# A change to a kernel

A Trainium2 kernel in Tile. Each change is traced through the code before it is run; then its result is given, and at the end why.

## The inputs

From the reference program:

~~~python
D_MODEL = 1024
BATCH = 1
SEQ = 2048
DEPTH = 1
DEC_BATCH = 8
DEC_SEQ = 8
PAST_LEN = 4096
PAGE_SIZE = 128
HEAD_DIM = 64
ATT_HEADS = (D_MODEL // 2) // HEAD_DIM
ATT_KV_HEADS = ATT_HEADS // 4
ATT_GROUP = ATT_HEADS // ATT_KV_HEADS
WINDOW = 128
ATT_BLOCK = WINDOW
ROPE_THETA = 10000.0
GLA_HEADS = 4
GLA_DK = (D_MODEL // 4) // GLA_HEADS
GLA_DV = (D_MODEL // 2) // GLA_HEADS
GLA_RANK = 16
GLA_GATE_TEMP = 16.0
GLA_CHUNK = 16
D_FF = 4 * D_MODEL
ATT_WIDTH = ATT_HEADS * HEAD_DIM
KV_WIDTH = ATT_KV_HEADS * HEAD_DIM
GLA_KW = GLA_HEADS * GLA_DK
GLA_VW = GLA_HEADS * GLA_DV
MIX_WIDTH = ATT_WIDTH + GLA_VW
IN_WIDTH = ATT_WIDTH + 2 * KV_WIDTH + 2 * GLA_KW + 2 * GLA_VW + GLA_RANK
EPS = 1e-6
kernel_name = "hymba_swa_sink_gla_sandwich_step"
_drawn_inputs = setup_inputs
def setup_inputs(seed: int = 0) -> dict:
    key = jax.random.key(seed)
    ks = jax.random.split(key, 20)
    nrm = jax.random.normal
    f32 = jnp.float32
    return {
        "x_prompt": nrm(ks[0], (BATCH, SEQ, D_MODEL), f32),
        "x_sample": nrm(ks[1], (DEC_BATCH, DEC_SEQ, D_MODEL), f32),
        "cache_k": nrm(ks[2], (DEPTH, DEC_BATCH, WINDOW, ATT_KV_HEADS, HEAD_DIM), f32),
        "cache_v": nrm(ks[3], (DEPTH, DEC_BATCH, WINDOW, ATT_KV_HEADS, HEAD_DIM), f32),
        "state_gla": nrm(ks[4], (DEPTH, DEC_BATCH, GLA_HEADS, GLA_DK, GLA_DV), f32),
        "w_in": nrm(ks[5], (DEPTH, D_MODEL, IN_WIDTH), f32) * D_MODEL ** -0.5,
        "w_gk2": nrm(ks[6], (DEPTH, GLA_RANK, GLA_KW), f32) * GLA_RANK ** -0.5,
        "b_gk": 0.02 * nrm(ks[7], (DEPTH, GLA_KW), f32),
        "g_gla": 1.0 + 0.05 * nrm(ks[8], (DEPTH, GLA_DV), f32),
        "sinks": 0.5 * nrm(ks[9], (DEPTH, ATT_HEADS), f32),
        "w_out": nrm(ks[10], (DEPTH, MIX_WIDTH, D_MODEL), f32) * MIX_WIDTH ** -0.5,
        "g_mix_pre": 1.0 + 0.05 * nrm(ks[11], (DEPTH, D_MODEL), f32),
        "g_mix_post": 1.0 + 0.05 * nrm(ks[12], (DEPTH, D_MODEL), f32),
        "g_ffn_pre": 1.0 + 0.05 * nrm(ks[13], (DEPTH, D_MODEL), f32),
        "g_ffn_post": 1.0 + 0.05 * nrm(ks[14], (DEPTH, D_MODEL), f32),
        "w_up": nrm(ks[15], (DEPTH, D_MODEL, D_FF), f32) * D_MODEL ** -0.5,
        "w_down": nrm(ks[16], (DEPTH, D_FF, D_MODEL), f32) * D_FF ** -0.5,
    }
def setup_inputs(seed=0):
    import zlib
    import numpy as np
    out = dict(_drawn_inputs(seed))
    spreads = {}
    factors = {'b_gk': 6.329, 'sinks': 8.0}
    for name, (base, spread) in spreads.items():
        noise = np.random.default_rng([zlib.crc32(name.encode()), seed]).standard_normal(out[name].shape)
        drawn = base * np.exp(spread * noise) if base else spread * noise
        out[name] = jnp.asarray(drawn.astype(out[name].dtype))
    for name, factor in factors.items():
        out[name] = (out[name] * factor).astype(out[name].dtype)
    return out
~~~

## The kernel

This version passes the check below. Parts that the changes do not touch are left out, as marked.

~~~python
# ... lines 1 to 5 stand in the diff
import concourse.tile as tile
from concourse import mybir
from concourse.masks import make_identity
from concourse._compat import with_exitstack
F32 = mybir.dt.float32
F32R = mybir.dt.float32r
U8 = mybir.dt.uint8
# ... lines 13 to 15 left out
PSUM = bass.MemoryType.PSUM
DRAM = bass.MemoryType.DRAM
P = 128
D = 1024
KT = D // P
T = 2048
NB = T // P
DB, DT = 8, 8
NS = DB * DT
W = 128
HD = 64
# ... lines 27 to 30 left out
NTILE = NB + 1
A_W = 768
A_N = 384
# ... lines 34 to 36 left out
LEVELS = (1, 2, 4, 8, 16, 32, 64)
NL = len(LEVELS)
S_LEVELS = (4, 2, 1)
SL = len(S_LEVELS)
FC = 256
# ... lines 42 to 50 left out
G_EARLY, G_LATE = (3, 0), (1, 2)
A_FILL = ((11, 2, 0), (10, 0, 2), (10, 0, 0), (12, 1, 0))
A_LEAD, A_SPLIT, A_PL_FIRST = 14, (2, 1, 0, 0), ()
A_PLAN = [(name, (int(at[0]), at[1])) for name, at in dict(
    first="1B", hi1="3B", x1="1B", lo1="0A", x0="0C", rest="3A", lo0="3A", junk="2A", turn="1A", rstd="1A", vl="3B"
).items()]
G_FIRST = (0, 1)
G_NEXT = (NB, *range(2, NB))
# ... lines 59 to 64 stand in the diff
def _level_tables(n, seg, levels):
    p = np.arange(n)
    k, t = p[:, None], p[None, :]
    same = (k // seg) == (t // seg)
    cols, masks = [], []
    for b in levels:
        start = t // (2 * b) * (2 * b)
        right = (t % (2 * b)) >= b
        cols.append(np.where(right, (k >= start + b) & (k <= t), (k > t) & (k < start + b)))
        mask = ((k // (2 * b)) == (t // (2 * b))) & ((k % (2 * b)) < b)
        masks.append(mask[:, right[0]])
    cols.append(same & (k <= t))
# ... lines 77 to 92 left out
    _, suf, msk = _level_tables(P, P, LEVELS)
# ... lines 94 to 113 left out
def f32(ap):
    return ap.bitcast(F32)
class InOrder:
    def __init__(self, tc, engine):
        self.tc, self.engine, self.last = tc, engine, None
    def __getattr__(self, name):
        call = getattr(self.engine, name)
        def queued(*a, **k):
            ins = call(*a, **k)
            if self.last is not None:
                how = mybir.DependencyInfo(mybir.DependencyClass.NoSync, mybir.DependencyReason.DATA)
                self.tc.add_manual_dep(ins.ins, self.last, how, reason="in order")
# ... lines 126 to 129 left out
def hybrid_step_kernel(ctx: ExitStack, tc: tile.TileContext, I, O):
# ... lines 131 to 146 left out
    te, ac, dv = (InOrder(tc, engine) for engine in (nc.tensor, nc.scalar, nc.vector))
# ... lines 148 to 150 left out
        return ps.tile(shape, F32, tag=kind, name=name, bufs=1 if kind in "de" else 2)
# ... lines 152 to 156 left out
    cpool = ctx.enter_context(tc.tile_pool(name="cpool", bufs=1))
# ... lines 158 to 170 left out
    rstd_all = cpool.tile([P, NTILE], F32, name="rstd_all")
    def bcast(pool, src, n, name):
        t = pool.tile([P, n], F32, name=name)
        nc.sync.dma_start(t, src.partition_broadcast(P))
        return t
# ... lines 176 to 184 left out
    def split_copy(hi, lo, src, vector=nc.vector):
        nc.scalar.activation(hi, src, AF.Copy)
        vector.tensor_tensor(lo, src, f32(hi), op=ALU.subtract)
    def split_gained(wh, wl, raw, k):
        g = gcol[:, k : k + 1]
        ac.activation(wh, raw, AF.Copy, scale=g)
        dv.scalar_tensor_tensor(wl, raw, g, f32(wh), op0=ALU.mult, op1=ALU.subtract)
    def load_raw(stg, k, c0, n, name, tag="w_raw", bufs=2):
        raw = stg.tile([P, n], F32, tag=tag, name=f"{name}_raw{k}", bufs=bufs)
        nc.sync.dma_start(raw, w_in[k * P : (k + 1) * P, c0 : c0 + n])
        return raw
    def three(ps, lh, ll, rh, rl, first, last, engine=nc.tensor):
        engine.matmul(ps, lh, rh, start=first, stop=False)
        engine.matmul(ps, lh, rl, start=False, stop=False)
        engine.matmul(ps, ll, rh, start=False, stop=last)
    gcol = cpool.tile([P, KT], F32, name="gcol")
    with nc.allow_non_contiguous_dma(reason="a column of gains"):
        nc.sync.dma_start(gcol, I["g_mix_pre"][0].rearrange("(k p) -> p k", p=P))
    gw = {}
    def g_width(c):
        return G_AT[c + 1] - G_AT[c]
# ... lines 206 to 212 left out
    def split_gw(c, k, raw):
        hi, lo = (t[:, k, : g_width(c)] for t in gw[c][1:])
# ... lines 215 to 219 left out
        nc.gpsimd.tensor_tensor(lo, raw, f32(hi), op=ALU.subtract)
# ... lines 221 to 228 left out
    kp = open_pool("consts")
    sp = open_pool("a_s")
    sp.tile([P, 8], F32, name="a_edge")
    gxTs, ropes, xs_in, xTs, proj, qks, rots, heads, vals = {}, {}, {}, {}, {}, {}, {}, {}, {}
# ... lines 233 to 247 left out
        pt = bank([P, 4, P], kind, f"xT_{i}_{h}")
        for k in range(4):
            te.transpose(pt[:, k, :n], xs_in[i][:n, (h * 4 + k) * P : (h * 4 + k + 1) * P], ident[:n, :n])
        hi, lo = (t[:, kk, :n] for t in xTs[i])
# ... lines 252 to 272 left out
        cc = slice(c * A_N, (c + 1) * A_N)
# ... lines 274 to 281 left out
        ac.activation(out, src, AF.Copy, scale=rstd_all[: rows(i), i : i + 1])
    def take_first(i):
        n = rows(i)
        qks[i] = sp.tile([P, 10, HD], F32, tag="qk", name=f"qk_{i}", bufs=2)
# ... lines 286 to 304 left out
        rs = rstd_all[:n, i : i + 1]
        return lambda: dv.scalar_tensor_tensor(vl, vps, rs, f32(vh), op0=ALU.mult, op1=ALU.subtract)
    def rotate(i, engine=nc.gpsimd):
        n = rows(i)
        qk, rope = qks.pop(i), ropes.pop(i)
# ... lines 310 to 329 left out
    half_of = slice(HD), slice(HD, P)
    def heads_T(i):
# ... lines 332 to 363 left out
        def lo(r):
# ... lines 365 to 379 left out
    def unit(i, r, jj, mo):
        nkt = min(i + 1, 2)
        nk = nkt * P
        rr = half_of[r]
# ... lines 384 to 427 left out
        both, hi, lo = ([v[:, r, u] for v in vs] for u in (slice(2), 0, 1))
        both = [v.rearrange("p u d -> p (u d)") for v in both]
# ... lines 430 to 449 left out
    def sample_unit(c, r, cached, kcs, mo):
        yield
        qs, kns = heads[NB]
        rr = slice(r * HD, (r + 1) * HD)
# ... lines 454 to 462 left out
        for b4 in range(4):
            b = c * 4 + b4
            lq = qs[rr, b].rearrange("p j t -> p (j t)")
            o_ = slice(b4 * 32, b4 * 32 + 32)
# ... lines 467 to 479 left out
        ac.activation(s, s, AF.Exp, bias=neg, accum_out=den)
# ... lines 481 to 485 left out
        pt = bank([P, 2, P], "c", f"spt_{r}_{c}")
# ... lines 487 to 495 left out
        for b4 in range(4):
            o_ = slice(b4 * 32, b4 * 32 + 32)
# ... lines 498 to 511 left out
    gps, projected = {}, set()
    def projecting(i, xT, chunks, act=nc.scalar):
        n = rows(i)
        for c in chunks:
# ... lines 516 to 518 left out
            for k in range(KT):
                for u, (x, w) in enumerate(products):
                    te.matmul(
                        p_[:, : g_width(c)], x[:, k, :], w[:, k, : g_width(c)],
                        start=k + u == 0, stop=k == KT - 1 and u == len(products) - 1,
                    )
                    yield
            if i not in gps:
                gps[i] = gp_pool.tile([P, G_W], F32, tag="gp", name=f"gp_{i}", bufs=2)
# ... lines 528 to 538 stand in the diff
    def load_cache(name, c):
        t = sp.tile([P, 4, P], F32, tag=f"cache_{name}", name=f"c{name}_{c}", bufs=1)
        nc.sync.dma_start(t, I[f"cache_{name}"][0, c * 4 : c * 4 + 4].rearrange("b w h d -> w b (h d)"))
        return t
    def load_consts():
        raw = [gp_pool.tile([P, G_W], F32, tag="gp", name=f"c_raw{u}", bufs=2) for u in range(2)]
        nc.sync.dma_start(raw[0][:, :P], I["c_suf"])
        nc.sync.dma_start(raw[1][:, : I["c_rest"].shape[1]], I["c_rest"])
        suf = kp.tile([P, P], F32R, name="c_suf")
        nc.vector.tensor_copy(suf, raw[0][:, :P])
        at = [0]
        def part(n, shape, dtype):
            t = kp.tile([n, *shape], dtype, name=f"c_{at[0]}")
            w = int(np.prod(shape))
            src = raw[1][:n, at[0] : at[0] + w]
            nc.vector.tensor_copy(t.rearrange("p a b -> p (a b)") if len(shape) > 1 else t, src)
            at[0] += w
            return t
        msk = part(P, [NL, P // 2], U8)
        slev = part(NS, [(SL + 1) * NS], F32R)
        ssuf = part(NS, [NS], F32R)
        smsk = part(NS, [SL, NS // 2], U8)
        onehot = part(NS, [DB], F32)
        dmsk = kp.tile([P, P], U8, name="dmsk")
        nc.vector.tensor_copy(dmsk, ident)
# ... lines 564 to 570 stand in the diff
    sinkp = sp.tile([P, 2], F32, name="sinkp")
    def run(products, n=None):
        deque(products if n is None else islice(products, n), 0)
    def start():
# ... lines 575 to 579 left out
        def split(c, k):
            cc = slice(c * A_N, (c + 1) * A_N)
            split_gained(wh[:, k, cc], wl[:, k, cc], raws[c, k], k)
# ... lines 583 to 596 left out
        second = [project(i, 1, "b") for i in range(2)]
# ... lines 598 to 624 left out
        with nc.allow_non_contiguous_dma(reason="a few sinks"):
# ... lines 626 to 645 left out
        for left in heads_T(0).values():
# ... lines 647 to 649 left out
        te.matmul(pj, sel, sinkj, start=True, stop=True)
# ... lines 651 to 653 left out
        for _ in range(min(n, len(weights))):
# ... lines 655 to 658 left out
    early, late = (deque((c, k) for c in cs for k in range(KT)) for cs in (G_EARLY, G_LATE))
# ... lines 660 to 674 left out
    now, ahead, behind = next(queue), next(queue), iter(())
# ... lines 676 to 678 left out
    for i in range(NB):
# ... lines 680 to 691 left out
        if i == 4:
            wgk, suf, msk, slev, ssuf, smsk, dmsk, onehot, ggla = load_consts()
# ... lines 694 to 711 left out
        for u in range(4):
# ... lines 713 to 716 left out
            later = next(queue)
# ... lines 718 to 737 left out
            behind, now, ahead = now, ahead, later
    for left in todo.values():
# ... lines 740 to 742 left out
    for n in range(4):
        later = next(queue, None)
# ... lines 745 to 754 left out
        if later:
            next(later)
        run(fill, 13)
# ... lines 758 to 760 left out
        if ahead:
            next(ahead)
        next(now)
        behind, now, ahead = now, ahead, later
    next(behind)
    run(fill, 8)
    run(behind)
    store()
    run(fill)
    for name in "kv":
        win = O[f"{name}_win_sample"][0].rearrange("b w h d -> b w (h d)")
        nc.sync.dma_start(win[:, : W - DT], I[f"cache_{name}"][0][:, DT:].rearrange("b w h d -> b w (h d)"))
        nc.sync.dma_start(win[:, W - DT :], new_d[name].rearrange("(b t) d -> b t d", b=DB))
    sp.release()
    sp = open_pool("g_s")
# ... lines 776 to 793 stand in the diff
    x_first = x_place(G_NEXT[0])
    gp_s = sp.tile([P, G_W], F32, name="gp_s")
    s0_place = sp.tile([P, DB, P], F32, name="s0")
    s_dec = sp.tile([P, 2, SL + 1, NS], F32, name="s_dec")
    s_kd = sp.tile([NS, 256], F32, name="s_kd")
    s_xk = sp.tile([P, 2, SL, NS], F32, name="s_xk")
    s_xq = sp.tile([P, 2, SL, 2, NS // 2], F32, name="s_xq")
    s_qd = sp.tile([P, 2, 2, NS], F32, name="s_qd")
    s_at = sp.tile([NS, 4, NS], F32, name="s_at")
    s_oT = sp.tile([P, 4, NS], F32, name="s_oT")
    s_qk = sp.tile([P, 2, 2, NS], F32, name="s_qk")
    s_sg = sp.tile([NS, 512], F32, name="s_sg")
    s_kx = sp.tile([NS, 2, P], F32, name="s_kx")
    nc.vector.memset(s_kx[:32, 0, :], 1.0)
# ... lines 808 to 824 stand in the diff
        te.matmul(z[:n], gt[:17, :n], wgk, start=True, stop=True)
# ... lines 826 to 835 stand in the diff
        gr = gp[:n, 1024:1536]
        t = next(sgs) if n == P else s_sg
        nc.scalar.activation(t[:n], gr, AF.Abs)
        nc.scalar.activation(t[:n], t[:n], AF.Exp, scale=-1.0)
        nc.scalar.activation(t[:n], t[:n], AF.Ln, bias=1.0)
# ... lines 841 to 848 stand in the diff
        for g in range(2):
# ... lines 850 to 863 stand in the diff
        qr = halves(qk[:, :, 1, :], b)[1]
        for r in range(2):
            rr = slice(r * HD, (r + 1) * HD)
            nc.vector.tensor_tensor(
# ... lines 868 to 874 stand in the diff
            nc.scalar.activation(left, al, AF.Exp, scale=1.0 / 16)
        if 2 * b < P:
            nc.vector.tensor_tensor(al, al, br[..., b - 1 :].to_broadcast(list(al.shape)), op=ALU.add)
        nc.vector.tensor_tensor(br, br, bl[..., b - 1 :].to_broadcast(list(br.shape)), op=ALU.add)
    def put_level(at, gm, mk, b, n):
        dst = halves(at, b)[1]
        m = mk.rearrange("p (m b) -> p m b", b=b).unsqueeze(1).to_broadcast([n, 4, n // (2 * b), b])
        return nc.vector.copy_predicated(dst, m, gm.rearrange("p h (m b) -> p h m b", b=b))
    def put_diagonal(i, at, gp, n):
        pr = next(prs)
        nc.vector.scalar_tensor_tensor(pr[:n], gp[:n, 0:256], 0.125, gp[:n, 256:512], op0=ALU.mult, op1=ALU.mult)
        dg = sp.tile([P, 4], F32, tag="dg", name=f"dg_{i}", bufs=2)
        nc.vector.tensor_reduce(dg[:n], pr[:n].rearrange("p (h d) -> p h d", h=4), op=ALU.add, axis=AX.X)
        nc.vector.copy_predicated(
            at, dmsk[:n, :n].unsqueeze(1).to_broadcast([n, 4, n]), dg[:n].unsqueeze(2).to_broadcast([n, 4, n])
        )
    def finish_out(i, og_src, sg, n, kind):
# ... lines 892 to 895 left out
        rs = sp.tile([P, 4], F32, tag="ors", name=f"ors_{i}", bufs=2)
# ... lines 897 to 903 left out
        for _ in range(S_WAIT[1] if i == NB else 1):
            yield 44, True
        pt = bank([P, 4, P], kind, f"ogT_{i}")
        for h in range(4):
            te.transpose(pt[:, h, :n], og[:n, h, :], ident[:n, :n])
        if i == NB - 1:
            hi, lo = late_mix
# ... lines 911 to 916 left out
    def decayed(i, ahead=False):
        assert (i, 3) in projected
        parts = yield from decays(i, gps[i], P, ahead=ahead)
# ... lines 920 to 923 left out
        before, after = next(befores), next(afters)
        nc.vector.tensor_copy(before, tT)
        nc.gpsimd.memset(after, 0.0)
        pre[i] = *parts[1:], before, after
    def gla(i, gp, og=iter(())):
        assert {(i, 0), (i, 1)} <= projected
        lh, ll, before, after = pre.pop(i)
        next(og, None)
        qk = qk_T(i, gp, P)
        dec = next(decs)
        yield G_FILL[0] if i else 24, True
        deque(og, 0)
        kd = next(kds)
        e_ = bank([P, 256], "d", f"es_{i}")
        te.matmul(e_, suf, lh, start=True, stop=False)
# ... lines 939 to 945 stand in the diff
        with tc.issue_after(ex.ins):
# ... lines 947 to 959 stand in the diff
                yield G_GM, l0 < NL - 1
            gm = bank([P, 2, 4, P // 2], "c", f"gm_{i}_{l0}")
# ... lines 962 to 974 stand in the diff
                next(following, None)
            if l0 == NL - 1:
                ds = bank([P, 2, P], "d", f"ds_{i}")
                for h in range(4):
                    te.matmul(
                        ds[half_of[h % 2], h // 2], kd[:, h * HD : (h + 1) * HD], gv[:, h * P : (h + 1) * P],
                        start=True, stop=True,
                    )
            for l in range(l0, min(l0 + 2, NL)):
                if l == NL - 1:
                    for g in range(2):
                        hh = slice(2 * g, 2 * g + 2)
                        nc.scalar.activation(at[:HD, hh, HD:], gm[half_of[g], l - l0, hh], AF.Copy)
# ... lines 988 to 1019 stand in the diff
        state = I["state_gla"][0].rearrange("b (g h) k v -> g (h k) b v", g=2)
# ... lines 1021 to 1026 stand in the diff
        qk = qk_T(i, gp, NS, "b")
        yield
        e_ = bank([P, 2, (SL + 1) * NS], "b", "se")
        for g in range(2):
            te.matmul(e_[:, g], lh[:NS, g * P : (g + 1) * P], slev, start=True, stop=False)
            te.matmul(e_[:, g], ll[:NS, g * P : (g + 1) * P], slev, start=False, stop=True)
        nc.scalar.activation(s_dec.rearrange("p g l t -> p g (l t)"), e_, AF.Exp, scale=1.0 / 16)
        yield
        e_ = bank([P, 256], "b", "ses")
        te.matmul(e_[:NS], ssuf, lh[:NS], start=True, stop=False)
        te.matmul(e_[:NS], ssuf, ll[:NS], start=False, stop=True)
        nc.scalar.activation(s_kd, e_[:NS], AF.Exp, scale=1.0 / 16)
        nc.vector.tensor_tensor(s_kd, s_kd, gp[:NS, 256:512], op=ALU.mult)
        for l, b in enumerate(S_LEVELS):
            leveled(s_xk, s_xq, s_dec, qk, l, b, NS)
        for r in range(2):
            rr = slice(r * HD, (r + 1) * HD)
            nc.vector.tensor_tensor(s_qd[rr, :, r, :], qk[rr, :, 1, :], s_dec[rr, :, SL, :], op=ALU.mult)
        put_diagonal(i, s_at, gp, NS)
        yield
        gm = bank([P, SL, 4, NS // 2], "b", "sgm")
# ... lines 1048 to 1058 left out
        for g in range(2):
# ... lines 1060 to 1066 left out
            for b2 in range(DB // 2):
                for u in range(2):
                    hot = onehot[:, b2 * 2 + u : b2 * 2 + u + 1]
                    nc.vector.tensor_scalar(s_kx[:, u], s_kd[:, g * P : (g + 1) * P], hot, None, op0=ALU.mult)
                yield
                ds = bank([P, 2, P], "b", f"sds_{g}_{b2}")
                for u in range(2):
                    for r, rr in enumerate(half_of):
                        h = 2 * g + r
                        te.matmul(ds[rr, u], s_kx[:, u, rr], gv[:, h * P : (h + 1) * P], start=True, stop=True)
                dst = s0[:, b2 * 2 : b2 * 2 + 2, :]
                nc.vector.tensor_tensor(dst, dst, ds, op=ALU.add)
            nc.sync.dma_start(O["gla_sample"][0, :, 2 * g : 2 * g + 2].rearrange("b h k v -> (h k) b v"), s0)
# ... lines 1080 to 1083 left out
        yield
        ob = bank([P, 4, P], "b", "s_ob")
        for h in range(4):
# ... lines 1087 to 1101 stand in the diff
        p_, c = gw[G_ORDER[0]][0], G_ORDER[0]
        m = p_.tile([P, 3, KT, P], F32R, tag=f"w{c}{(B_ORDER.index(i) + 1) % 2}", name=f"mt_{i}")
        ks = KT // 2 if i == NB - 1 else KT
        nc.sync.dma_start(f32(m[:, 0, :ks, :n]), mix_d[i][:, :ks])
        yield
        if i == NB:
            split_copy(m[:, 1, :, :NS], m[:, 1, :, NS:], f32(m[:, 0, :, :NS]))
            mixes[i] = m[:, 1], None
            return
        split_copy(m[:, 1, :ks, :n], m[:, 2, :ks, :n], f32(m[:, 0, :ks, :n]))
        parts = [[m[:, u, k, :n] for k in range(ks)] for u in (1, 2)]
        if i == NB - 1:
            for t, late in zip(parts, late_mix):
                t.extend(late[:, h, :] for h in range(4))
        mixes[i] = parts
    def out_projecting(te, i, banks, kinds="aabb"):
        if i not in mixes:
            deque(load_mix(i), 0)
        mh, ml = mixes.pop(i)
        for c in range(2):
            p_ = next_bank(kinds, f"out_{i}_{c}")
            cc = slice(c * 512, (c + 1) * 512)
            for k in range(KT):
                if i == NB:
                    products = [(mh[:, k], w) for w in wo[k]]
                else:
                    products = (mh[k], wo[k][0]), (mh[k], wo[k][1]), (ml[k], wo[k][0])
                for u, (x, w) in enumerate(products):
                    te.matmul(p_, x, w[:, cc], start=k + u == 0, stop=k == KT - 1 and u == len(products) - 1)
                    yield
            banks.append(p_)
    def out_proj(i):
        banks = []
        for _ in out_projecting(nc.tensor, i, banks):
            pass
        return banks
    def load_wo(ks, c):
        parts = [gw[c][0].tile([P, 3, D], F32R, tag=f"w{c}{u}", name=f"wo{u}_{c}") for u in range(2)]
        if len(ks) == 2:
            late_mix.extend(t[:, 2, :512].rearrange("p (h t) -> p h t", h=4) for t in parts)
        for n, k in enumerate(ks):
            wo[k] = [t[:, n, :] for t in parts]
            raw = raws[k % 4]
            if k < 4:
                for r in range(2):
                    e0 = r * 256 + k * HD
# ... lines 1148 to 1154 stand in the diff
        for c in range(2):
            scalar.activation(
                junk[:n, c * 512 : (c + 1) * 512], banks[c][:n], AF.Square, accum_out=ssq[:n, c : c + 1]
            )
        vector.tensor_tensor(ssq[:n, 0:1], ssq[:n, 0:1], ssq[:n, 1:2], op=ALU.add)
        rsqrt_mean(edge, ssq[:n, 3:4], ssq[:n, 0:1], n, D, vector=vector)
    def products():
        xT = {G_NEXT[0]: load_T(G_NEXT[0], x_first)}
        for i, after in zip(G_NEXT, (*G_NEXT[1:], None)):
            if after is not None:
                xT[after] = load_T(after, x_place(after))
            loads, later = iter(()), iter(())
            for c, ks in zip(G_ORDER, WO_PARTS):
                for n, _ in enumerate(projecting(i, xT[i], (c,))):
# ... lines 1169 to 1171 left out
                if after is None:
                    if c == G_ORDER[0]:
                        deque(loads, 0)
                        raws.extend(x_place("raw", (P, D), F32))
                        raws.extend((s0_place.rearrange("p b v -> p (b v)"), gp_s[:, :D]))
                    elif c == G_ORDER[1]:
                        loads = chain(first_mixes(), load_wo(ks, c))
                    else:
                        later = chain(later, load_wo(ks, c))
        deque(loads, 0)
        deque(side, 0)
        pair, third = B_ORDER[:2], B_ORDER[2]
        pairs = [(mixes.pop(i), [next_bank("aabb", f"out_{i}_{c}") for c in range(2)]) for i in pair]
# ... lines 1185 to 1192 stand in the diff
                elif k == 7 and banks is pairs[0][1]:
                    deque(loading, 0)
                for c, p_ in enumerate(banks):
                    cc = slice(c * 512, (c + 1) * 512)
                    for u, (x, w) in enumerate(((mh[k], wo[k][0]), (mh[k], wo[k][1]), (ml[k], wo[k][0]))):
                        te.matmul(
                            p_, x, w[:, cc], start=k + u == 0, stop=k == KT - 1 and u == 2, skip_group_check=True
                        )
                        yield
        for i, banks in early:
            mean_square(i, banks, raws[0])
        loading = load_mix(B_ORDER[3])
        next(loading)
        banks = []
        early.append((third, banks))
        for n, _ in enumerate(out_projecting(te, third, banks, "cc")):
            if n == KT * 3:
# ... lines 1210 to 1215 stand in the diff
    gps[NB] = gp_s
    for i in range(NB):
        parts = [gla(i, gps[i], ogs_of.pop(i - 1, iter(())))]
        if i == 0:
            parts = [(n or (12, True) for n in decayed(i)), *parts]
        for n, free in chain.from_iterable(parts):
            deque(islice(fill, n // 2), 0)
            for _ in range(free):
# ... lines 1224 to 1229 stand in the diff
    kp.release()
    gp_pool.release()
    h_pools = {p: open_pool(f"h_{p}") for p in H_EARLY}
    hs_pool = open_pool("h_s")
    H = {}
    def h_place(sb, p):
        H[p] = [h_pools[p].tile([P, KT // 2, BT], F32R, tag=f"h{p}{u}", name=f"H{p}{u}_{sb}", bufs=1) for u in range(2)]
    def open_pools(to, names, label, side="left"):
        to.update({name: open_pool(f"{label}_{name}", side) for name in names})
    def close_pools(pools, names=None):
        for name in list(pools)[::-1] if names is None else names[::-1]:
            pools.pop(name).release()
    for p in H_EARLY:
        h_place(0, p)
    U, R = {}, {}
# ... lines 1245 to 1248 left out
    def t_place(half, shape, name):
        return U["t"].tile(shape, F32, tag=f"t{half}", name=name, bufs=1)
    def sums_place(sb, j):
        sums[sb, j] = U["st1"].tile([P, 7, KT // 2, P], F32, tag="st", name=f"ht_{sb}_{j}", bufs=1)
    sums = {}
    sums_place(0, 0)
    gpost, gpre = (t_place(u, [P, D], name) for u, name in enumerate(("gpost", "gpre")))
    for t, name in ((gpost, "g_mix_post"), (gpre, "g_ffn_pre")):
        nc.sync.dma_start(t, I[name][0].partition_broadcast(P))
    def load_x(i, sync=nc.sync):
        if i == B_ORDER[-1]:
            x = s_first[:, 4:6].rearrange("p a t -> p (a t)")
# ... lines 1261 to 1267 stand in the diff
    def residual(i, banks, scalar=nc.scalar, vector=nc.vector, tensor=nc.tensor, sync=nc.sync, kinds=None):
        n = rows(i)
        at, pair = B_ORDER.index(i), i in B_ORDER[-2:]
        x = res_x.pop(i, None) or load_x(i)[0]
        ssq = ends[at % 2]
        if i == B_ORDER[-1]:
            x1 = s_second[:, 4:6].rearrange("p a t -> p (a t)")
        else:
            x1 = hs_pool.tile([P, D], F32, tag=f"h{at % 2}", name=f"x1_{i}", bufs=1)
        if i == NB:
            banks = [folded(x1[:NS, c * 512 : (c + 1) * 512], p_) for c, p_ in enumerate(banks)]
            junk = x1[NS:]
        else:
            junk = x1
        if at > 1:
            mean_square(i, banks, junk, scalar, vector)
        rs = ssq[:, 3:5]
        yield
        for c in range(2):
            cc = slice(c * 512, (c + 1) * 512)
            vector.scalar_tensor_tensor(
# ... lines 1289 to 1300 stand in the diff
        if pair:
            sums[i] = t_place(0, [P, 2, BT], "ht_last") if second else s_second[:, 2:4]
            order = (1, 0) if second else (0, 1)
        elif i < NB and not second and i:
            sums_place(sb, j)
        for h in range(2):
            kk = slice(h * 4, h * 4 + 4)
            if kinds is None:
                pt = next_bank("cdce", f"xnT_{i}_{h}")
            else:
                pt = bank([P, 512], kinds[h], f"xnT_{i}_{h}")
            pt = pt.rearrange("p (k t) -> p k t", k=4)
            for k in range(4):
                tensor.transpose(pt[:, k, :n], x1[:n, (h * 4 + k) * P : (h * 4 + k + 1) * P], ident[:n, :n])
            if i == NB:
                split_copy(xsT[:, kk, :NS], xsT[:, kk, NS:], pt[:, :, :NS], vector)
                continue
            if pair:
                scalar.activation(sums[i][:, order[h]], pt.rearrange("p k t -> p (k t)"), AF.Copy)
# ... lines 1320 to 1352 left out
        for u, raw in enumerate(h_raws[p]):
# ... lines 1354 to 1357 left out
        for u, raw in enumerate(h_raws.pop(p)):
# ... lines 1359 to 1365 left out
            (hs_pool if other else U["raw"]).tile(
                [P, KT // 2, FC], F32, tag=f"{'h' if other else 'raw'}{c}", name=f"raw{c}_{g}", bufs=1
            )
            for c in range(2)
        ]
        for c, raw in enumerate(raws[g]):
# ... lines 1372 to 1374 left out
        vector.tensor_tensor(lo, src, f32(hi), op=ALU.subtract)
# ... lines 1376 to 1383 left out
    def sums_13(g):
        (a11, a21), (a12, a22) = quarters(g)
        sums[g] = t = U["t13"].tile([P, KT // 2, 2, P], F32, tag="t", name=f"t13_{g}", bufs=1)
        dv.tensor_tensor(t[:, :, 0], a21, a22, op=ALU.add)
        dv.tensor_tensor(t[:, :, 1], a11, a21, op=ALU.subtract)
    def sums_24(g):
        (a11, a21), (a12, a22) = quarters(g)
        t = sums[g]
        dv.tensor_tensor(t[:, :, 0], t[:, :, 0], a11, op=ALU.subtract)
        dv.tensor_tensor(t[:, :, 1], a12, t[:, :, 0], op=ALU.subtract)
    def split_sums(g, n):
        halves_[g, n] = parts = [
            U[f"s{n}{'hl'[u]}"].tile([P, KT // 2, 2, P], F32R, tag="s", name=f"s{n}{u}_{g}", bufs=1) for u in range(2)
        ]
        split_by(ac, dv, *parts, sums[g])
# ... lines 1399 to 1405 stand in the diff
            split_up(0, 1, nc.scalar, nc.vector)
            (a11, a21), (a12, a22) = quarters(0)
            halves_[0, 13] = [
# ... lines 1409 to 1411 left out
            nc.vector.tensor_tensor(a21, a11, a21, op=ALU.subtract)
            for n_, src in enumerate((a22, a21)):
                split_by(nc.scalar, nc.vector, *(t[:, :, n_] for t in halves_[0, 13]), src)
            nc.vector.tensor_tensor(a22, a22, a11, op=ALU.subtract)
            nc.vector.tensor_tensor(a12, a12, a22, op=ALU.subtract)
    res = residual(*early.pop(0), sync=sy)
    run(res, 5)
    if B_ORDER[-1] not in mixes:
        deque(load_mix(B_ORDER[-1]), 0)
    mh, ml = mixes.pop(B_ORDER[-1])
    last_banks = [next_bank("aabb", f"out_{B_ORDER[-1]}_{c}") for c in range(2)]
    for k in range(KT):
        for c in range(2):
            for u, (x, w) in enumerate(((mh[k], wo[k][0]), (mh[k], wo[k][1]), (ml[k], wo[k][0]))):
# ... lines 1426 to 1450 left out
    res = residual(B_ORDER[-1], last_banks, ac, dv, te, sy, "dc")
# ... lines 1452 to 1466 left out
        if (g, at) not in SUM_AT:
# ... lines 1468 to 1479 left out
    kept, later = [], []
    def up(g, before):
        sb, fc = divmod(g, NFC)
        s = U[f"st{g % 2}"].tile([P, 7, BT], F32, tag="st", name=f"st_{g}", bufs=1) if g > 1 else (s_first, s_second)[g]
        first, more = g == 0, g + 1 < NG
        X, Z, Y, V = (bank([P, BT], kind, f"u{kind}_{g}") for kind in ("ab"[first], "c", "ba"[first], "de"[g % 2]))
        sam = bank([P, BT], "b", f"sam_{fc}") if sb == 0 else None
        for p in UP_FIRST if g < 2 else UP_ORDER:
            if 0 < p < 8:
                out = {1: X, 2: X, 5: Z, 3: Z, 7: V, 4: V, 6: Y}[p]
                hi, lo = H[p]
# ... lines 1491 to 1500 left out
            if p == 1:
# ... lines 1502 to 1522 left out
                if g == NFC - 3:
                    pairs = load_pair()
# ... lines 1525 to 1580 left out
            elif p == 8 and sb == 0:
                both = U["sam"].tile([P, FC], F32, tag="sam", name=f"both_{fc}", bufs=1)
# ... lines 1583 to 1655 left out
        at = (n - wide - 1) % 5 if n >= wide else n % 4
# ... lines 1657 to 1700 left out
    one, two = slice(0, 512), slice(512, D)
# ... lines 1702 to 1706 left out
            x1s[i] = Dp["x1"].tile([P, D], F32, tag="x1", name=f"fx1_{i}", bufs=6)
# ... lines 1708 to 1712 left out
        rs = Dp["n"].tile([P, 1], F32, tag="frs", name=f"frs_{i}", bufs=2)
# ... lines 1714 to 1722 left out
        x1 = x1s.pop(i)
# ... lines 1724 to 1731 left out
        x1, fg, ssq = ending[i]
# ... lines 1733 to 1747 left out
        for i, at, home in ((a, 1, "fa"), (b, 6, "fb")):
# ... lines 1749 to 1865 left out
        for _ in range(1 + (sb == 1 and p == late)):
# ... lines 1867 to 1886 left out
def kernel(**inputs):
# ... lines 1888 to 1890 left out
    arrays, ins, outs = {}, {}, {}
# ... lines 1892 to 1894 left out
        ins[name] = nc.dram_tensor(f"in_{name}", a.shape, mybir.dt.from_np(a.dtype), kind="ExternalInput").ap()
    for name, shape in _OUTS:
        outs[name] = nc.dram_tensor(f"out_{name}", shape, F32, kind="ExternalOutput").ap()
# ... lines 1898 to 1901 left out
~~~

## The check

Each version is built for the chip and then run in the instruction-level simulator with its race detector on. The run must end, and the outputs must be finite and agree with the reference within bounds. A version can fail by a data race, a semaphore race, a deadlock, NaN or inf, wrong values, a read of memory that it has not written, or a refusal by the build. The simulator fills memory that was never written with NaN and refuses most reads of bytes that still belong to an earlier tile. Tile gives a tile its slot at its first write; tiles of one tag take their slots in the order in which the code first writes them, while other ready work may be reordered; a deadlock over slots is found when the kernel is built. The race detector takes semaphore waits and drains, with what follows from them, as order. Queue order serves between TensorE's matmuls and transposes, except in the row-tile case below; on another engine it does not order a compute instruction's write after an earlier compute instruction's read, whatever the distance. It also counts as data races, when nothing orders them, two engines on one PSUM bank and 32-partition quadrant, reads included; two matmuls from different row tiles of one tiling mode into one bank and quadrant; and two Pool instructions in which different Q7 cores both read or both write the same 16 partitions, the cores being counted from each operand's start partition. A wait on an engine's compute instruction covers its earlier compute instructions. Most reads of SBUF or PSUM bytes last written under another tensor's name are refused, padding included.

## Change 1, to the kernel above

~~~diff
--- before.py
+++ after.py
@@ -1,5 +1,5 @@
 from collections import deque
-from contextlib import ExitStack
+from contextlib import ExitStack, nullcontext
 from itertools import chain, cycle, islice
 import numpy as np
 import concourse.bass as bass
@@ -59,6 +59,7 @@
 G_ORDER = (3, 0, 1, 2)
 G_FILL, G_GM = (38, 14, 13), 9
 G_LAST = 32
+G_HELD = 5
 S_WAIT = (2, 3, 6)
 WO_PARTS = ((), (0, 1, 2), (3, 4, 5), (6, 7))
 B_ORDER = (*(j + b for j in range(4) for b in (0, 4)), NB, *(j + b for j in range(4) for b in (8, 12)))
@@ -528,11 +529,12 @@
             out = gps[i][:n, G_AT[c] : G_AT[c + 1]]
             if i == NB:
                 act.activation(out, p_[:NS, : g_width(c)], AF.Copy, scale=rstd_all[:n, i : i + 1])
-                second = (s_sg, s_dec[:NS].rearrange("p g l t -> p (g l t)"))[c % 2][:, : g_width(c)]
+                second = (
+                    s_sg, s_xk[:NS].rearrange("p g l t -> p (g l t)"),
+                    s_xq[:NS].rearrange("p g l r t -> p (g l r t)"), s_dec[:NS].rearrange("p g l t -> p (g l t)"),
+                )[c][:, : g_width(c)]
                 act.activation(second, p_[NS:, : g_width(c)], AF.Copy)
-                nc.vector.scalar_tensor_tensor(
-                    out, second, rstd_all[:n, i : i + 1], out, op0=ALU.mult, op1=ALU.add
-                )
+                seconds.append((out, second))
             else:
                 act.activation(out, p_[:, : g_width(c)], AF.Copy, scale=rstd_all[:n, i : i + 1])
             projected.add((i, c))
@@ -564,7 +566,9 @@
         wgk = kp.tile([17, 256], F32, name="wgk")
         nc.sync.dma_start(wgk[:16], I["w_gk2"][0])
         nc.sync.dma_start(wgk[16:17], I["b_gk"])
-        ggla = bcast(kp, I["g_gla"][0], P, "ggla")
+        ggla = kp.tile([P, P], F32, name="ggla")[:, :1]
+        with nc.allow_non_contiguous_dma(reason="a column of gains"):
+            nc.sync.dma_start(ggla, I["g_gla"][0].rearrange("(p a) -> p a", a=1))
         return wgk, suf, msk, slev, ssuf, smsk, dmsk, onehot, ggla
     amask = sp.tile([P, 2 * P], F32, name="amask")
     smask = sp.tile([P, 2, W + NS], F32, name="smask")
@@ -776,18 +780,20 @@
     sp.tile([P, 112], F32, name="g_edge")
     def places(name, shape, n=1, kind=F32):
         return cycle([sp.tile(shape, kind, name=f"{name}{u}") for u in range(n)])
-    S = [sp.tile([P, 2, 2 * P], F32, name=f"S{u}") for u in range(2)]
+    S = [sp.tile([P, 2, P], F32, name=f"S{u}") for u in range(2)]
     glrT = [sp.tile([32, P], F32, name=f"glrT{u}") for u in range(2)]
     AT = sp.tile([P, 4, P], F32, name="AT")
     kds = places("kd", [P, 256], 2)
     ogs, mos = places("og", [P, 4, P]), places("mo", [P, 4, P])
     XK = sp.tile([P, 2, NL, P], F32, name="XK")
-    XQ = sp.tile([P, 2, NL, 2, P // 2], F32, name="XQ")
+    XQ = sp.tile([P, NL, 2, 2, P // 2], F32, name="XQ")
     sgs, prs = places("sg", [P, 512]), places("pr", [P, 256])
     qds = places("qd", [P, 2, P], 2)
-    decs = places("dec", [P, 2, NL + 1, P])
+    decs = places("dec", [P, NL + 1, 2, P])
     befores, afters = places("before", [P, 2, P]), places("after", [P, 2, P])
-    qks = places("qk", [P, 2, 2, P], 2)
+    gks, gqs = places("gk", [P, 2, P]), places("gq", [P, 2, P])
+    both = [sp.tile([P, 2, 2, P], F32, name=f"gqr{u}") for u in range(2)]
+    gqrs = cycle(both)
     zts, lhs, lls = places("zt", [P, 256], 2), places("lh", [P, 256], 2, F32R), places("ll", [P, 256], 2, F32R)
     def x_place(name, shape=(P, KT, P), kind=F32R):
         return [sp.tile(list(shape), kind, tag=f"gx{u}", name=f"gx{u}_{name}", bufs=2) for u in range(2)]
@@ -808,17 +814,26 @@
     for u in range(2):
         nc.vector.memset(glrT[u], 1.0)
         nc.vector.memset(S[u], 0.0)
+        nc.vector.memset(both[u], 0.0)
     nc.vector.memset(AT, 0.0)
     nc.vector.memset(XQ, 0.0)
     nc.gpsimd.memset(XK, 0.0)
-    for t in (s_xk, s_xq, s_qd, s_at):
+    for t in (s_qd, s_at):
         nc.gpsimd.memset(t, 0.0)
+    def add_seconds():
+        with tc.issue_after(puts[0].ins):
+            for out, second in seconds:
+                nc.vector.scalar_tensor_tensor(
+                    out, second, rstd_all[:NS, NB : NB + 1], out, op0=ALU.mult, op1=ALU.add
+                )
+        for t in (s_xk, s_xq):
+            nc.gpsimd.memset(t, 0.0)
     def decays(i, gp, n, kind="d", ahead=False):
         assert {(i, c) for c in range(4)} <= projected or i < NB
         gt = glrT[i % 2] if i < NB else s_kx[:32, 0, :]
         pg = bank([P, P], "c" if ahead else kind, f"pg_{i}")
         te.transpose(pg[:16, :n], gp[:n, 1536:1552], ident[:n, :n])
-        nc.vector.tensor_copy(gt[:16, :n], pg[:16, :n])
+        turned[i] = nc.vector.tensor_copy(gt[:16, :n], pg[:16, :n])
         for _ in range(S_WAIT[0] if i == NB else 1):
             yield 8, True
         z = bank([P, 256], kind, f"z_{i}")
@@ -826,10 +841,11 @@
         t = next(zts)
         nc.scalar.activation(t[:n], z[:n], AF.Abs)
         nc.scalar.activation(t[:n], t[:n], AF.Exp, scale=-1.0)
-        nc.scalar.activation(t[:n], t[:n], AF.Ln, bias=1.0)
-        nc.vector.scalar_tensor_tensor(t[:n], z[:n], 0.0, t[:n], op0=ALU.min, op1=ALU.subtract)
+        ln = nc.scalar.activation(t[:n], t[:n], AF.Ln, bias=1.0)
+        stt = nc.vector.scalar_tensor_tensor(t[:n], z[:n], 0.0, t[:n], op0=ALU.min, op1=ALU.subtract)
         lh, ll = next(lhs), next(lls)
-        nc.vector.tensor_copy(lh[:n], t[:n])
+        logs[i] = ln, stt
+        nc.scalar.activation(lh[:n], t[:n], AF.Copy)
         nc.vector.tensor_tensor(ll[:n], t[:n], f32(lh[:n]), op=ALU.subtract)
         return t, lh, ll
     def gate(i, gp, n):
@@ -841,8 +857,6 @@
         nc.vector.scalar_tensor_tensor(t[:n], gr, 0.0, t[:n], op0=ALU.min, op1=ALU.subtract)
         nc.scalar.activation(t[:n], t[:n], AF.Exp)
         nc.gpsimd.tensor_tensor(t[:n], t[:n], gr, op=ALU.mult)
-        t4 = t[:n].rearrange("p (h d) -> p h d", h=4)
-        nc.gpsimd.tensor_tensor(t4, t4, ggla[:n].unsqueeze(1).to_broadcast([n, 4, P]), op=ALU.mult)
         return t
     def qk_T(i, gp, n, kind="d"):
         pt = bank([P, 2, 2, n], kind, f"gqk_{i}")
@@ -850,14 +864,32 @@
             for a in range(2):
                 src = gp[:n, (1 - a) * 256 + g * P : (1 - a) * 256 + (g + 1) * P]
                 te.transpose(pt[:, g, a, :], src, ident[:n, :n])
-        qk = next(qks) if n == P else s_qk
-        nc.vector.tensor_copy(qk[:, :, 0, :], pt[:, :, 0, :])
-        nc.scalar.activation(qk[:, :, 1, :], pt[:, :, 1, :], AF.Copy, scale=0.125)
-        return qk
+        if n < P:
+            nc.vector.tensor_copy(s_qk[:, :, 0, :], pt[:, :, 0, :])
+            nc.scalar.activation(s_qk[:, :, 1, :], pt[:, :, 1, :], AF.Copy, scale=0.125)
+            return s_qk
+        k, q, qr = next(gks), next(gqs), next(gqrs)
+        nc.vector.tensor_copy(k, pt[:, :, 0, :])
+        for r, rr in enumerate(half_of):
+            nc.scalar.activation(qr[rr, r], pt[rr, :, 1, :], AF.Copy, scale=0.125)
+        nc.scalar.activation(q, pt[:, :, 1, :], AF.Copy, scale=0.125)
+        return k, q, qr
     def halves(t, b):
         v = t.rearrange("p g (m s b) -> p s g m b", s=2, b=b)
         return v[:, 0], v[:, 1]
     def leveled(xk, xq, dec, qk, l, b, n):
+        if n == P:
+            k, _, qr = qk
+            if xk is not None:
+                dl = halves(dec[:, l], b)[0]
+                nc.vector.tensor_tensor(halves(xk[:, :, l, :], b)[0], dl, halves(k, b)[0], op=ALU.mult)
+            qr = qr.rearrange("p r g t -> p r (g t)").rearrange("p r (m s b) -> p s r m b", s=2, b=b)[:, 1]
+            dr = dec[:, l].rearrange("p g t -> p (g t)").rearrange("p (m s b) -> p s m b", s=2, b=b)[:, 1]
+            nc.vector.tensor_tensor(
+                xq[:, l].rearrange("p r g t -> p r (g t)").rearrange("p r (m b) -> p r m b", b=b), qr,
+                dr.unsqueeze(1).to_broadcast(list(qr.shape)), op=ALU.mult,
+            )
+            return
         dl, dr = halves(dec[:, :, l, :], b)
         if xk is not None:
             nc.vector.tensor_tensor(halves(xk[:, :, l, :n], b)[0], dl, halves(qk[:, :, 0, :], b)[0], op=ALU.mult)
@@ -868,7 +900,7 @@
                 xq[rr, :, l, r, : n // 2].rearrange("p g (m b) -> p g m b", b=b), dr[rr], qr[rr], op=ALU.mult
             )
     def level_sums(before, after, dec, l, b):
-        left, right = halves(dec[:, :, l, :], b)
+        left, right = halves(dec[:, l], b)
         (bl, br), al = halves(before, b), halves(after, b)[0]
         nc.scalar.activation(right, br, AF.Exp, scale=1.0 / 16)
         if l:
@@ -939,7 +971,7 @@
         te.matmul(e_, suf, ll, start=False, stop=True)
         ex = nc.scalar.activation(kd, e_, AF.Exp, scale=1.0 / 16)
         nc.gpsimd.tensor_tensor(kd, kd, gp[:, 256:512], op=ALU.mult)
-        ahead = (i + 1, 3) in projected
+        ahead = (i + 1, 3) in projected and i < NB - 4
         following = decayed(i + 1, ahead) if i < NB - 1 else iter(())
         if ahead:
             next(following, None)
@@ -947,13 +979,21 @@
             sg = gate(i, gp, P)
         at = AT
         put_diagonal(i, at, gp, P)
+        held = i in (0, NB - 1)
+        qd = next(qds)
+        def last_levels():
+            for l in range(G_HELD, NL):
+                leveled(XK, XQ, dec, qk, l, LEVELS[l], P)
+            nc.vector.tensor_tensor(qd, qk[1], dec[:, NL], op=ALU.mult)
         for l, b in enumerate(LEVELS):
             level_sums(before, after, dec, l, b)
-            leveled(XK if l else None, XQ, dec, qk, l, b, P)
+            if l < G_HELD:
+                leveled(XK if l else None, XQ, dec, qk, l, b, P)
         yield G_FILL[1] if i < NB - 1 else G_LAST, 2
-        nc.scalar.activation(dec[:, :, NL, :], before, AF.Exp, scale=1.0 / 16)
-        qd = next(qds)
-        nc.vector.tensor_tensor(qd, qk[:, :, 1, :], dec[:, :, NL, :], op=ALU.mult)
+        nc.scalar.activation(dec[:, NL], before, AF.Exp, scale=1.0 / 16)
+        if not held:
+            with tc.issue_after(turned[i + 1].ins) if ahead else nullcontext():
+                last_levels()
         gv = gp[:, 512:1024]
         for l0 in range(0, NL, 2):
             if l0:
@@ -962,13 +1002,13 @@
             for l in range(l0, min(l0 + 2, NL)):
                 for g in range(2):
                     hh = slice(2 * g, 2 * g + 2)
-                    keys = XK[:, g, l, :] if l else qk[:, g, 0, :]
+                    keys = XK[:, g, l, :] if l else qk[0][:, g, :]
                     if l == NL - 1:
-                        te.matmul(gm[half_of[g], l - l0, hh], keys[:, :HD], XQ[:, g, l], start=True, stop=True)
+                        te.matmul(gm[half_of[g], l - l0, hh], keys[:, :HD], XQ[:, l, :, g], start=True, stop=True)
                         continue
                     for u, uu in enumerate(half_of):
                         te.matmul(
-                            gm[uu, l - l0, hh, u * 32 : u * 32 + 32], keys[:, uu], XQ[:, g, l, :, u * 32 : u * 32 + 32],
+                            gm[uu, l - l0, hh, u * 32 : u * 32 + 32], keys[:, uu], XQ[:, l, :, g, u * 32 : u * 32 + 32],
                             start=True, stop=True,
                         )
             if not (ahead and l0 == 2):
@@ -988,32 +1028,30 @@
                     continue
                 for u, uu in enumerate(half_of):
                     put = put_level(at[uu, :, uu], gm[uu, l - l0, :, u * 32 : u * 32 + 32], msk[uu, l, u * 32 : u * 32 + 32], LEVELS[l], HD)
+            if held and l0 == 0:
+                puts[i] = put
+                with tc.issue_after(put.ins):
+                    last_levels()
         So, Sn = S[i % 2], S[(i + 1) % 2]
         for g in range(2):
-            for r in range(2):
-                rr, cc = slice(r * HD, (r + 1) * HD), slice(r * P, (r + 1) * P)
-                nc.vector.scalar_tensor_tensor(
-                    Sn[rr, g, cc], So[rr, g, cc], dec[rr, g, NL, P - 1 : P], ds[rr, g],
-                    op0=ALU.mult, op1=ALU.add,
-                )
-        puts[0] = put
+            nc.vector.scalar_tensor_tensor(
+                Sn[:, g], So[:, g], dec[:, NL, g, P - 1 : P], ds[:, g], op0=ALU.mult, op1=ALU.add
+            )
+        puts["last"] = put
         yield G_FILL[2], 2
         o_ = bank([P, 4, P], "e", f"o_{i}")
-        for g in range(2):
-            hh = slice(2 * g, 2 * g + 2)
+        for h in range(4):
+            g, rr = h // 2, half_of[h % 2]
             if i > 0:
-                te.matmul(o_[:, hh].rearrange("p r v -> p (r v)"), qd[:, g, :], So[:, g, :], start=True, stop=False)
-            for h in (2 * g, 2 * g + 1):
-                te.matmul(
-                    o_[:, h, :], at[:, h, :], gv[:, h * P : (h + 1) * P], start=i == 0, stop=i == 0 or h % 2 == 1
-                )
+                te.matmul(o_[:, h, :], qd[rr, g, :], So[rr, g, :], start=True, stop=False)
+            te.matmul(o_[:, h, :], at[:, h, :], gv[:, h * P : (h + 1) * P], start=i == 0, stop=True)
         ogs_of[i] = og = finish_out(i, lambda h: o_[:, h, :], sg, P, "e")
         if i == NB - 1:
             yield from og
             for g in range(2):
                 for r in range(2):
                     nc.sync.dma_start(
-                        O["gla_prompt"][0, 0, 2 * g + r], Sn[r * HD : (r + 1) * HD, g, r * P : (r + 1) * P]
+                        O["gla_prompt"][0, 0, 2 * g + r], Sn[r * HD : (r + 1) * HD, g]
                     )
     def gla_sample(gp):
         i = NB
@@ -1021,6 +1059,7 @@
         s0 = s0_place
         nc.sync.dma_start(s0, state[0])
         gv = gp[:NS, 512:1024]
+        yield
         _, lh, ll = yield from decays(i, gp, NS, "b")
         sg = gate(i, gp, NS)
         yield
@@ -1087,15 +1126,17 @@
             te.transpose(ob[:NS, h, :], s_oT[:, h, :], ident)
         yield from finish_out(i, lambda h: ob[:NS, h, :], sg, NS, "b")
     def first_mixes():
+        ln, lh = logs[NB - 1]
         for i in B_ORDER[:2]:
-            deque(load_mix(i), 0)
+            with tc.issue_after(ln.ins), tc.issue_after(lh.ins):
+                deque(load_mix(i), 0)
             yield
     def load_mix(i, lo=None, hi=None):
         n = rows(i)
         if lo is not None:
             nc.sync.dma_start(f32(lo), mix_d[i])
             yield
-            with tc.issue_after(puts[0].ins):
+            with tc.issue_after(puts["last"].ins):
                 split_copy(hi, lo, f32(lo))
             mixes[i] = [[t[:, k, :] for k in range(KT)] for t in (hi, lo)]
             return
@@ -1148,7 +1189,12 @@
                     nc.sync.dma_start(raw[r * HD : (r + 1) * HD], w_out[e0 : e0 + HD, :])
             else:
                 nc.sync.dma_start(raw, w_out[k * P : (k + 1) * P, :])
-            split_copy(*wo[k], raw)
+            if k < 4:
+                split_copy(*wo[k], raw)
+            else:
+                hi, lo = wo[k]
+                nc.scalar.activation(hi, raw, AF.Copy, scale=ggla)
+                nc.vector.scalar_tensor_tensor(lo, raw, ggla, f32(hi), op0=ALU.mult, op1=ALU.subtract)
             yield
     def mean_square(i, banks, junk, scalar=nc.scalar, vector=nc.vector):
         n, ssq = rows(i), ends[B_ORDER.index(i) % 2]
@@ -1185,8 +1231,11 @@
         early.extend((i, banks) for i, (_, banks) in zip(pair, pairs))
         for k in range(KT):
             for (mh, ml), banks in pairs:
-                if k < 5 and banks is pairs[0][1]:
+                if k < 4 and banks is pairs[0][1]:
                     next(later)
+                elif k == 4 and banks is pairs[0][1]:
+                    with tc.issue_after(puts[NB - 1].ins):
+                        next(later)
                 elif k == 5 and banks is pairs[0][1]:
                     loading = load_mix(third, *x_place("mt"))
                     next(loading)
@@ -1210,6 +1259,7 @@
                 deque(loading, 0)
             yield
     wo, pre, ogs_of, mixes, raws, late_mix, puts = {}, {}, {}, {}, [], [], {}
+    turned, logs, seconds = {}, {}, []
     early = []
     fill = products()
     side = iter(())
@@ -1224,6 +1274,7 @@
                 next(side, None)
             deque(islice(fill, n - n // 2), 0)
         if i == 0:
+            add_seconds()
             side = gla_sample(gp_s[:NS])
     deque(fill, 0)
     sp.release()
@@ -1261,7 +1312,7 @@
             return x, sync.dma_start(x, x_rows(i))
         x = R["x"].tile([P, D], F32, tag="x", name=f"bx_{i}", bufs=2)
         return x, sync.dma_start(x[: rows(i)], x_rows(i))
-    res_x = {}
+    res_x, steps = {}, {}
     for i in B_ORDER[:2]:
         res_x[i], loaded = load_x(i)
     sy = InOrder(tc, nc.sync)
@@ -1289,12 +1340,12 @@
                 x1[:n, cc], banks[c][:n], rs[:n, 0:1], gpost[:n, cc], op0=ALU.mult, op1=ALU.mult
             )
         yield
-        vector.tensor_tensor(x[:n], x1[:n], x[:n], op=ALU.add)
+        steps[i] = [vector.tensor_tensor(x[:n], x1[:n], x[:n], op=ALU.add)]
         sync.dma_start(x1_d[i], x[:n])
         scalar.activation(x1[:n], x[:n], AF.Square, accum_out=ssq[:n, 2:3])
         rsqrt_mean(edge, rs[:n, 1:2], ssq[:n, 2:3], n, D, vector=vector)
         yield
-        vector.scalar_tensor_tensor(x1[:n], x[:n], rs[:n, 1:2], gpre[:n], op0=ALU.mult, op1=ALU.mult)
+        steps[i].append(vector.scalar_tensor_tensor(x1[:n], x[:n], rs[:n, 1:2], gpre[:n], op0=ALU.mult, op1=ALU.mult))
         yield
         sb, j, second = i // 8, i % 4, i % 8 >= 4
         q = slice(j * P, (j + 1) * P)
@@ -1399,7 +1450,13 @@
     run(residual(*early.pop(0), kinds="de"))
     for n, i in enumerate(B_ORDER[3:-1], 1):
         early.append((i, out_proj(i)))
-        run(residual(*early.pop(0), kinds="de" if n == 1 else None))
+        res = residual(*early.pop(0), kinds="de" if n == 1 else None)
+        if n == 1:
+            next(res)
+            for step in steps[B_ORDER[0]]:
+                with tc.issue_after(step.ins):
+                    next(res)
+        run(res)
         if n == len(B_ORDER) - 5:
             load_up(0)
             split_up(0, 0, nc.scalar, nc.vector)
~~~

### Trace

1. Hunks in order.
- Import of `nullcontext`; constant `G_HELD = 5`.
- `projecting`, sample tile: `second` is one of `s_sg`, `s_xk`, `s_xq`, `s_dec` by chunk; the add is deferred into `seconds`.
- `load_consts`: `ggla` becomes a [128,1] column, loaded by a strided DMA.
- `g_s` pool: `S` shrinks to [P,2,128]; `XQ` becomes [P,NL,2,2,64]; `dec` becomes [P,8,2,128]; `qks` gives way to `gks`, `gqs`, `both`.
- Memsets: `both` zeroed; those of `s_xk`, `s_xq` move into the new `add_seconds`.
- `decays`: records `turned`, `logs`; `lh` is written by ScalarE.
- `gate`: the `ggla` multiply is removed.
- `qk_T`: writes `k`, `q`, `qr` from PSUM tile `pt`.
- `leveled`, `level_sums`: new layouts for n == P.
- `gla`: `ahead` limited to i < 12; levels 5, 6 and `qd` move into `last_levels`.
- Level matmuls index `XQ[:, l, :, g]`; `held` tiles run `last_levels` after the first `put`.
- State update on whole `S[:, g]`; output matmuls into `o_` (bank tag "e") per head; output DMA index.
- `gla_sample`: one more `yield`.
- `first_mixes`, `load_mix`, `products`, `residual`: `issue_after` edges, `puts["last"]`, `steps`.
- `load_wo`: rows k >= 4 scaled by `ggla`.
- Main loop: `add_seconds()` after tile 0.

2. Do the `second` places fit? Widths are `s_sg` 512, `s_xk` 2·3·64 = 384, `s_xq` 2·3·2·32 = 384, `s_dec` 2·4·64 = 512 for c = 0..3. `G_AT` is left out. The slice `[:, : g_width(c)]` needs chunks 1 and 2 at 384 or less. The highest column used is 1552 in `gp[:n, 1536:1552]`, and 512+384+384+512 = 1792 covers that.

3. Are all four adds traced before the sample's reads? `G_NEXT` starts with NB, so the sample projects first in `fill`. `add_seconds()` runs after tile 0, just before `side = gla_sample(...)`. `assert {(i, c) for c in range(4)} <= projected or i < NB` fires only when `decays` starts, one `yield` later. The fill at i = 0: `decayed(0)` gives 8+12, then `gla` gives 24, `G_FILL[1]` = 14, three times `G_GM` = 9, `G_FILL[2]` = 13; about 98 steps. The sample branch in `out_projecting` uses two products per k; with that count 4·8·2 = 64 matmuls, so 65 steps, suffice. The `products` lines of `projecting` are left out. The memsets of `s_xk`, `s_xq` are traced after the adds that read them and before `leveled(s_xk, ...)`, so the zero halves are restored under the same names.

4. Is moving the gain correct? The gain is per value column d of each head. Rows k·128..k·128+127 of `w_out` for k = 4..7 belong to GLA head k−4, partition p = d. `scale=ggla` multiplies row p by g[p], the same product as before. `lo = raw*ggla − hi` has all SBUF operands starting at partition 0. Only column 0 of the `ggla` tile is read, and the DMA writes it. `kp.release()` comes after `deque(fill, 0)`.

5. New `leveled`. `qr` is [p, r, g, t]; `qk_T` writes `qr[rr, r]` on half r's partitions only, and `memset(both[u], 0.0)` supplies the other half. The merged (g t) axis has 256 elements; for b = 1, m = 128; for b = 64, m = 2. Since 128 is a multiple of 2b, blocks never straddle g, and the right halves pack to (g, 64), which matches `xq[:, l]` as [r, g, 64]. Each operand has three free dims. `XQ[:, l, :, g]` yields [p, r, 64], the shape that `XQ[:, g, l]` had.

6. One place each for `k` and `q`: tile i+1's copies follow tile i's matmul read `qk[0][:, g, :]` and the `qd` multiply in trace order. These are tracked accesses of one tile, so the cost is a wait, with no stale value.

7. PSUM `pt` in `qk_T`: VectorE reads `pt[:, :, 0, :]`, ScalarE makes three reads of the same bank. The tracker serializes two engines on one bank within a tensor, which covers the two added reads. The bias-free copies read and write from the same start partition, 0 or 64.

8. `last_levels` timing. Not held (i = 1..14): it is traced after `dec[:, NL]` is written and before the level matmuls. Held (i = 0, 15): it is traced at l0 = 0, before l0 = 4 reads level 5 and l0 = 6 reads level 6. `turned[i + 1]` exists when `ahead`, because `next(following, None)` ran the transpose and copy. The edge to `put` cannot cycle: `put` needs levels 0 and 1 only.

9. State. `ds[half_of[h % 2], h // 2]` already places head 2g+r on partitions r·64.., slot g. The new `Sn[:, g]` has that layout, and the scalar `dec[:, NL, g, P - 1 : P]` is per partition. The output DMA reads `Sn[r*HD:(r+1)*HD, g]`, head 2g+r. Values agree.

10. Output matmuls, accumulation bits. `o_` is [P,4,128] fp32, 2048 bytes per partition, one bank. Per head: `qd` matmul with start, then `at` matmul accumulating. Head h+1's start clears the bank's bits after head h's group is finished; only bits are cleared, so the sums stand. At i = 0 each `at` matmul starts alone.

11. Output matmuls, row tiles. Before, `qd[:, g, :]` with `So[:, g, :]` contracted over 128 partitions. Now `te.matmul(o_[:, h, :], qd[rr, g, :], So[rr, g, :], ...)` contracts over 64. At i = 1:
- h = 0: rows 0–63, columns 0–127 of the bank; then the 128-row `at` matmul.
- h = 1: rows 64–127, columns 128–255.
- h = 2: rows 0–63; h = 3: rows 64–127.

`qd[rr, g, :]` has 128 free elements, so each writes all four quadrants of the one "e" bank. The Trainium skill, "TensorE: Matmul & The Clock Gate", says the row tile comes from where the operands start in SBUF; h = 0 and h = 1 are therefore different row tiles of the same 64×128 mode. The Trainium skill, "PSUM — Partial Sum Buffer", says different row tiles may not reach one bank at the same time and that software has to synchronise them.

12. Does anything order them? `InOrder` adds a `NoSync` edge, which is queue order alone. The two write disjoint columns of one tile, and Tile gives two TensorE instructions on a bank queue order only. The check excludes queue order across row tiles. The `at` matmul between them is another TensorE instruction, with no semaphore or drain. Operand waits on VectorE for `qd`, `So` and `put` say nothing about the h = 0 matmul, issued after those producers. The passing code's `ds` and `gm` matmuls differ: `ds` contracts all 128 rows and varies the output quadrant, and `gm` uses `keys[:, uu]` on all partitions. The pair h = 0, h = 1 remains unordered from i = 1 on.

13. Remaining edges. `logs[NB - 1]` is set in `decayed(15)` during `gla(14)`; `ahead` is false from i = 12. `puts[NB - 1]` is set at l0 = 0 of `gla(15)`. Whether `fill` reaches these lookups later depends on left-out lines 1169–1171. `steps[B_ORDER[0]]` holds two entries after the earlier `run(residual(...))`, and `residual` has at least four yields for three `next` calls.

14. Space, bytes per partition: `S` −2048, `qks` −4096, `gks` and `gqs` +2048, `both` +4096; net zero.

15. Weighing. No build refusal follows from the printed lines; the lookups of step 13 are possible failures on unseen lines only. The row-tile pair of steps 11–12 occurs on every schedule, first at tile 1, while values, layouts and initial writes close. The forecast is a data race reported on the `o_` bank.

Verdict before the run: it fails with a data race (chance of passing: 27 in 100).

### Result

The version failed with a data race.

~~~text
PsumBankConflict: PSUM bank conflict (core 0): PE WRITE(o_1_5578) and the earlier PE WRITE(o_1_5578) both use PSUM bank 5, partitions 0-31, and nothing orders them: the earlier instruction is PE instruction #2349 and engine PE is only synchronized with PE instructions through #2325. PSUM collision: two Tensor Engine matmuls from different row tiles (stationary operands at SBUF partitions 0 and 64, tiling mode 64x128) write the same PSUM bank quadrant (partitions 0-127 and 0-127) without ordering. The PE array runs different row tiles of one tiling mode concurrently; on trn2 this is NRT error 1004 (PSUM_COLLISION) at 4 or more fp32 columns per matmul and silently wrong sums at 1-2 columns.
Prior Instruction I-5579 :  PE Matmult out=[dt.float32@o_1_5578_set:[[512, 128], [1, 128]]] in=[dt.float32@S1_4933_set:[[256, 64], [1, 128]], dt.float32@qd1_4946_set:[[256, 64], [1, 128]]] start_tensor_calc=True stop_tensor_calc=False tile_size=(64, 128) tile_position=(0, 0) 
Current Instruction I-5581 :  PE Matmult out=[dt.float32@o_1_5578_set+128:[[512, 128], [1, 128]]] in=[dt.float32@S1_4933_set+16384:[[256, 64], [1, 128]], dt.float32@qd1_4946_set+16384:[[256, 64], [1, 128]]] start_tensor_calc=True stop_tensor_calc=False tile_size=(64, 128) tile_position=(64, 0) 
~~~

## Trying a fix

Steps 11 and 12 found this fault. The message's S1 and qd1 matmuls into `o_1` are h = 0 and h = 1: stationary partitions 0 and 64, mode 64x128, offset +128, bank 5. The repair must contract all 128 rows, with zeros silencing the other head.

~~~diff
--- before.py
+++ after.py
@@ -789,5 +789,5 @@
     XQ = sp.tile([P, NL, 2, 2, P // 2], F32, name="XQ")
     sgs, prs = places("sg", [P, 512]), places("pr", [P, 256])
-    qds = places("qd", [P, 2, P], 2)
+    qds = places("qd", [P, 2, 2, P])
     decs = places("dec", [P, NL + 1, 2, P])
     befores, afters = places("before", [P, 2, P]), places("after", [P, 2, P])
@@ -817,4 +817,5 @@
         nc.vector.memset(both[u], 0.0)
     nc.vector.memset(AT, 0.0)
+    nc.vector.memset(next(qds), 0.0)
     nc.vector.memset(XQ, 0.0)
     nc.gpsimd.memset(XK, 0.0)
@@ -985,5 +986,6 @@
             for l in range(G_HELD, NL):
                 leveled(XK, XQ, dec, qk, l, LEVELS[l], P)
-            nc.vector.tensor_tensor(qd, qk[1], dec[:, NL], op=ALU.mult)
+            for r, rr in enumerate(half_of):
+                nc.vector.tensor_tensor(qd[rr, r], qk[1][rr], dec[rr, NL], op=ALU.mult)
         for l, b in enumerate(LEVELS):
             level_sums(before, after, dec, l, b)
@@ -1042,7 +1044,7 @@
         o_ = bank([P, 4, P], "e", f"o_{i}")
         for h in range(4):
-            g, rr = h // 2, half_of[h % 2]
+            g, r = divmod(h, 2)
             if i > 0:
-                te.matmul(o_[:, h, :], qd[rr, g, :], So[rr, g, :], start=True, stop=False)
+                te.matmul(o_[:, h, :], qd[:, r, g, :], So[:, g, :], start=True, stop=False)
             te.matmul(o_[:, h, :], at[:, h, :], gv[:, h * P : (h + 1) * P], start=i == 0, stop=True)
         ogs_of[i] = og = finish_out(i, lambda h: o_[:, h, :], sg, P, "e")
~~~

Every matmul into `o_` now uses all 128 rows, so queue order serves. Zeroed halves of `qd` multiply finite state and add nothing. One `qd` of 2048 bytes replaces two of 1024, so space and later offsets stay. The single place makes the next tile's multiply wait for this tile's matmuls, all traced earlier, so no cycle follows. The remaining risk is a second fault behind the first, perhaps in the new ordering edges or unseen lines. Chance of passing: 77 in 100.

The patched version passed the check.

The run confirms that the check finds no further fault; the patched version was not run on a chip. The patch cures the fault: one row tile remains, and the smaller `S` stays. It gives up the second `qd` place, so a tile's `qd` multiplies wait for the previous tile's matmuls. "The repair must contract all 128 rows" is too strong: separate PSUM tiles, or a wait, would also serve.

## Why change 1 failed

Two row tiles of one mode need synchronising by software before they share a bank and quadrant; the message and the Trainium skill, "PSUM — Partial Sum Buffer", give this rule. Before the change `qd[:, g, :]` and `So[:, g, :]` spanned all 128 rows, so one row tile wrote the bank and queue order served.

That page measured error 1004 for such pairs; whether the intervening matmul keeps them apart in time on a chip was not tested.

The trace in hindsight. Steps 11 and 12 decided the verdict and hold. Step 1's "after the first `put`" is loose: at l0 = 0 four puts are made, and `puts[i]` holds the last of them.

Steps 2, 3 and 13 rested on left-out lines: `G_AT`, the `products` of `projecting`, and when `fill` reaches `logs[NB - 1]` and `puts[NB - 1]`. Step 2 compared the widths only as a sum, not chunk by chunk. The failing version built and got as far as the race report, which settles the lookups and the slices. The patch leaves those lines alone, so the pass of the patched version supports step 3 in the simulator. It showed no second fault.

To carry over. When a change slices matmul operands so that they start at different row-tile partitions (0, 32, 64 or 96), check whether two row tiles of one tiling mode write the same PSUM bank and quadrant. TensorE queue order does not separate them. Zero-padded 128-row operands, separate PSUM tiles or a wait on the earlier matmul remove the conflict.
